# A change to a kernel

A Trainium2 kernel in Tile. Each change is traced through the code before it is run; then its result is given, and at the end why.

## The inputs

From the reference program:

~~~python
D_MODEL = 1024
BATCH = 1
SEQ = 2048
DEPTH = 1
HEAD_DIM = 64
MIX_WIDTH = D_MODEL
ATTN_HEADS = 6
ATTN_KV_HEADS = 2
ATTN_GROUP = ATTN_HEADS // ATTN_KV_HEADS
ATTN_WIDTH = ATTN_HEADS * HEAD_DIM
ATTN_KV_WIDTH = ATTN_KV_HEADS * HEAD_DIM
WINDOW = 128
BLOCK_Q = 128
N_BUCKETS = 32
MAX_EXACT = N_BUCKETS // 2
MAX_DISTANCE = WINDOW
RWKV_HEADS = 6
RWKV_HEAD_DIM = 64
RWKV_WIDTH = RWKV_HEADS * RWKV_HEAD_DIM
D_DECAY_LORA = 32
D_AAA_LORA = 32
D_MV_LORA = 16
D_GATE_LORA = 64
RWKV_SHIFT_COLS = 3 * RWKV_WIDTH + D_DECAY_LORA + D_AAA_LORA + D_GATE_LORA
MEM_TOKENS = 256
MEM_HEADS = 4
MEM_WIDTH = MIX_WIDTH - ATTN_WIDTH - RWKV_WIDTH
IN_BASE = ATTN_WIDTH + 2 * ATTN_KV_WIDTH + RWKV_SHIFT_COLS + MEM_WIDTH
D_FF = 2816
CONV_WIDTH = 3
EPS = 1e-6
GN_EPS = 64e-5
L2_EPS = 1e-12
kernel_name = "hybrid_swa_rwkv7_memory_convffn"
~~~

The reference program's inputs, by name, type and shape:

~~~text
x: float32 [1, 2048, 1024]
mem: float32 [1, 256, 1024]
rel_bias: float32 [32, 6]
mix_norm_g: float32 [1, 1024]
w_in: float32 [1, 1024, 2176]
w_in_vres: float32 [0, 1024, 16]
attn_q_norm: float32 [1, 64]
attn_k_norm: float32 [1, 64]
attn_sinks: float32 [1, 6]
rwkv_mu: float32 [1, 1280]
rwkv_mu_vres: float32 [0, 16]
rwkv_w0: float32 [1, 384]
rwkv_w2: float32 [1, 32, 384]
rwkv_a0: float32 [1, 384]
rwkv_a2: float32 [1, 32, 384]
rwkv_v0: float32 [0, 384]
rwkv_v2: float32 [0, 16, 384]
rwkv_g2: float32 [1, 64, 384]
rwkv_k_k: float32 [1, 384]
rwkv_k_a: float32 [1, 384]
rwkv_r_k: float32 [1, 6, 64]
rwkv_ln_w: float32 [1, 384]
rwkv_ln_b: float32 [1, 384]
mem_norm_g: float32 [1, 1024]
w_mem_kv: float32 [1, 1024, 512]
mem_q_norm: float32 [1, 64]
mem_k_norm: float32 [1, 64]
w_out: float32 [1, 1024, 1024]
ffn_norm_g: float32 [1, 1024]
w_up: float32 [1, 1024, 5632]
conv_w: float32 [1, 3, 5632]
conv_b: float32 [1, 5632]
w_down: float32 [1, 2816, 1024]
~~~

## The kernel

This version passes the check below. Parts that the changes do not touch are left out, as marked.

~~~python
import heapq
import math
import re
from contextlib import ExitStack, contextmanager
import numpy as np
import concourse.bass as bass
from concourse import mybir
F32 = mybir.dt.float32
F32R = mybir.dt.float32r
I32 = mybir.dt.int32
AF = mybir.ActivationFunctionType
ALU = mybir.AluOpType
AX = mybir.AxisListType
PSUM = bass.MemoryType.PSUM
P = 128
SEQ = 2048
D = 1024
KC = D // P
NT = SEQ // P
BLK = 512
NB = SEQ // BLK
TPB = BLK // P
# ... lines 23 to 44 left out
class View:
# ... lines 46 to 49 left out
    def __getitem__(self, idx):
        idx = idx if isinstance(idx, tuple) else (idx,)
        shape, box = [], []
        for d, n in enumerate(self.shape):
            i = idx[d] if d < len(idx) else slice(None)
            if isinstance(i, slice):
# ... lines 56 to 61 left out
    def rearrange(self, pat, **kw):
        lhs, rhs = ([g.strip("()").split() for g in re.findall(r"\([^)]*\)|\S+", s)] for s in pat.split("->"))
        size = dict(kw)
        for g, n in zip(lhs, self.shape):
            free = [x for x in g if x not in size]
            for x in free:
                size[x] = n // math.prod(size[y] for y in g if y != x)
        return self._to(("rearrange", (pat,), kw), [math.prod(size[x] for x in g) for g in rhs])
    def bitcast(self, dt):
        return self._to(("bitcast", (dt,), {}), self.shape, dt=dt)
    def unsqueeze(self, i):
        return self._to(("unsqueeze", (i,), {}), self.shape[:i] + (1,) + self.shape[i:])
    def broadcast_to(self, shape):
        return self._to(("broadcast_to", (shape,), {}), shape)
    def ap(self, off, pattern):
        return self._to(("ap", (off, pattern), {}), [n for _, n in pattern])
# ... lines 78 to 84 left out
        self.pool, self.shape, self.dt, self.name, self.tag, self.bufs = pool, shape, dt, name, tag, bufs
# ... lines 86 to 92 left out
    def __init__(self, name, bufs, space=None, side=None):
        self.name, self.bufs, self.space, self.side = name, bufs, space, side
        self.rings, self.users, self.obj = {}, [], None
    def tile(self, shape, dt, name, tag=None, bufs=None):
        t = Tile_(self, shape, dt, name, tag, bufs or self.bufs)
        return View(t, (), shape, tuple((0, n) for n in shape), dt)
class Op:
    __slots__ = ("eng", "fn", "a", "k", "dur", "lat", "deps", "succ", "n", "ready", "start", "end", "low", "level", "order", "head", "boost")
class Recorder:
# ... lines 102 to 111 left out
    def pool(self, name, bufs, space=None, side=None):
# ... lines 113 to 131 left out
    def add(self, eng, fn, a, k):
# ... lines 133 to 137 left out
        for v, w in [(v, False) for v in ins] + [(v, True) for v in outs]:
            t = v.t
            o.deps.add(t.pool.op)
# ... lines 141 to 144 left out
            for p, b, pw in t.log:
                if (w or pw) and p is not o and all(x0 < y1 and y0 < x1 for (x0, x1), (y0, y1) in zip(b, box)):
                    o.deps.add(p)
# ... lines 148 to 294 left out
class Engine_:
    def __init__(self, rec, name):
        self.rec, self.name = rec, name
    def __getattr__(self, fn):
        return lambda *a, **k: self.rec.add(self.name, fn, a, k)
# ... lines 300 to 315 left out
def cost(eng, fn, a, k):
# ... lines 317 to 338 left out
    if eng == "gpsimd":
        if k.get("op") == ALU.pow:
# ... lines 341 to 347 left out
class K:
# ... lines 349 to 351 left out
    def consts(self):
        nc, tc, a = self.nc, self.tc, self.a
        p = self.rec.pool("const", 1)
        self.cp = p
        c = p.tile([P, CSTW], F32, name="cst")
        nc.sync.dma_start(out=c[:, 0:P], in_=a["cst"][:, 0:P])
        nc.sync.dma_start(out=c[:, P:], in_=a["cst"][:, P:])
        self.c = {n: c[:, o:o + w] for n, (o, w) in CST.items()}
        pp = p.tile([P, PPW], F32, name="pp")
        nc.sync.dma_start(out=pp, in_=a["pp"])
        self.pp = {n: pp[:, o:o + w] for n, (o, w) in PPC.items()}
        self.ident = self.c["ident"]
        self.mh = self.cp.tile([P, 10], F32, name="mh")
        nc.vector.memset(self.mh, -0.5)
        self.one = self.cp.tile([P, 1], F32, name="one")
        nc.vector.memset(self.one, 1.0)
    def bcast(self, tile, vec, n):
        self.nc.sync.dma_start(out=tile, in_=bass.AP(vec.tensor, 0, [[0, P], [1, n]]))
    def setup(self, p, r):
        nc, a = self.nc, self.a
        v = nc.vector
        self.lnw = p.tile([P, 384], F32, name="lnw")
        self.bcast(self.lnw, a["rwkv_ln_w"], 384)
        self.lnb = p.tile([P, 384], F32, name="lnb")
        self.bcast(self.lnb, a["rwkv_ln_b"], 384)
        self.sink = p.tile([P, 6], F32, name="sink")
        self.bcast(self.sink, a["attn_sinks"], 6)
        self.w2 = p.tile([98, 384], F32R, name="w2")
        self.a2 = p.tile([96, 384], F32R, name="a2")
        self.g2 = [p.tile([P, 384], F32R, name=f"g2{n}") for n in "hl"]
        sel = self.c["sel"]
        for dst, src, n in ((self.w2, a["w2p"], 98), (self.a2, a["a2p"], 96)):
            raw, hi, lo = [r.tile([P, 384], F32R if k else F32, name="uv", bufs=4)[0:n] for k in range(3)]
            nc.sync.dma_start(out=raw, in_=src)
            self.split_in(raw, hi, lo)
            nc.vector.tensor_scalar(out=raw, in0=hi.bitcast(F32), scalar1=sel[0:n, 0:1], scalar2=None, op0=ALU.mult)
            nc.vector.scalar_tensor_tensor(out=dst, in0=lo.bitcast(F32), scalar=sel[0:n, 1:2], in1=raw,
                                           op0=ALU.mult, op1=ALU.add)
        raw = r.tile([P, 384], F32, name="uv", bufs=4)
        nc.sync.dma_start(out=raw, in_=a["g2p"])
        self.split_in(raw, *self.g2)
        pp = self.pp
        self.nkk = p.tile([P, 3], F32, name="nkk")
        v.tensor_scalar(out=self.nkk, in0=pp["k_k"], scalar1=-1.0, scalar2=None, op0=ALU.mult)
        self.hka = p.tile([P, 3], F32, name="hka")
        v.tensor_scalar(out=self.hka, in0=pp["k_a"], scalar1=0.5, scalar2=None, op0=ALU.mult)
        self.oka = p.tile([P, 3], F32, name="oka")
        v.tensor_scalar(out=self.oka, in0=pp["k_a"], scalar1=-0.5, scalar2=1.0, op0=ALU.mult, op1=ALU.add)
        self.ha0 = p.tile([P, 3], F32, name="ha0")
        v.tensor_scalar(out=self.ha0, in0=pp["a0"], scalar1=0.5, scalar2=None, op0=ALU.mult)
        self.ga = p.tile([P, 1], F32, name="ga")
        v.scalar_tensor_tensor(out=self.ga, in0=pp["gq"], scalar=0.125, in1=pp["gk"], op0=ALU.mult, op1=ALU.mult)
        self.gm = p.tile([P, 1], F32, name="gm")
        v.scalar_tensor_tensor(out=self.gm, in0=pp["gmq"], scalar=0.125, in1=pp["gmk"], op0=ALU.mult, op1=ALU.mult)
        self.om = p.tile([P, 10], F32, name="om")
        v.tensor_scalar(out=self.om, in0=pp["mu"], scalar1=-1.0, scalar2=1.0, op0=ALU.mult, op1=ALU.add)
        self.carry = [p.tile([P, 10], F32, name=f"carry{n}") for n in range(2)]
        nc.vector.memset(self.carry[0], 0.0)
        self.rsb = p.tile([P, NT, 10], F32, name="rsb")
# ... lines 411 to 417 stand in the diff
        for t in self.S + self.ND + [self.TD] + self.X:
            nc.gpsimd.memset(t, 0.0)
    def bias_table(self, ps, p):
        nc, a, ts = self.nc, self.a, p["t"]
        rb = p["x"].tile([33, 6], F32, name="rb", bufs=1)
        nc.vector.memset(rb[32:33], 1.0)
        nc.sync.dma_start(out=rb[0:32], in_=a["rel_bias"])
        oh = p["r"].tile([33, 384], F32, name="oh", tag="bkt", bufs=4)
        nc.sync.dma_start(out=oh, in_=a["oneh"])
        t = ps.tile([P, 512], F32, name="pb", tag="ip")
        nc.tensor.matmul(t[0:6, 0:384], rb, oh, start=True, stop=True)
        s = p["r"].tile([6, 384], F32, name="bs", tag="bkt", bufs=4)
        nc.vector.tensor_copy(out=s, in_=t[0:6, 0:384])
        d = self.dp.tile([6, 384], F32, name="bias_d")
        nc.sync.dma_start(out=d, in_=s)
        ex = p["r"].tile([P, P], F32, name="ex", tag="bkt", bufs=4)
        nc.sync.dma_start(out=ex, in_=a["exch"])
        yield
        for q in range(3):
            tb = p["r"].tile([P, 2, 256], F32, name="tb", tag="ar", bufs=2)
            nc.sync.dma_start(out=tb, in_=d.ap(2 * q * 384, [[1, P], [384, 2], [1, 256]]))
            t = ps.tile([P, 512], F32, name="pb2", tag="ip")
            nc.tensor.matmul(t, ex, tb.rearrange("p h k -> p (h k)"), start=True, stop=True)
            o = p["r"].tile([P, 512], F32, name="tbo", tag="ar", bufs=2)
            nc.vector.tensor_copy(out=o, in_=t)
            self.later(self.dbias[:, q * 512:(q + 1) * 512], o)
    def split_in(self, raw, hi, lo):
        self.nc.scalar.copy(out=hi, in_=raw)
        self.nc.vector.tensor_tensor(out=lo, in0=raw, in1=hi.bitcast(F32), op=ALU.subtract)
        return hi, lo
    def piece(self, wp, src, q, n=(4, 4), raw=None, pre="w"):
        if raw is None:
            raw = wp.tile([P, 512], F32, name=pre + "raw", bufs=n[0])
        self.nc.sync.dma_start(out=raw, in_=src[:, q * 512:(q + 1) * 512])
        return self.split_in(raw, *(wp.tile([P, 512], F32R, name=pre + k, bufs=n[1]) for k in ("hi", "lo")))
    def kept(self, wp, d, c, q, b, make, n):
        if b == 0:
            w = make()
            for i, t in enumerate(w):
                d[c, q, i] = self.dp.tile([P, 512], F32, name=f"dw{c}_{q}_{i}")
                self.nc.sync.dma_start(out=d[c, q, i], in_=t.bitcast(F32))
            return w
        w = [wp.tile([P, 512], F32R, name="w" + s, bufs=n) for s in ("hi", "lo")]
        for i, t in enumerate(w):
            self.nc.sync.dma_start(out=t.bitcast(F32), in_=d[c, q, i])
        return w
    def weights(self, wp, src, n=(4, 4), pre="w"):
        return [self.piece(wp, src, q, n, None, pre) for q in range(2)]
    def later(self, o, i):
        self.nc.sync.dma_start(out=o, in_=i)
    def rms(self, xt, xp, junk):
        nc = self.nc
        ss = xp.tile([P, 1], F32, name="ss", bufs=4)
        nc.scalar.activation(out=junk, in_=xt, func=AF.Square, accum_out=ss)
        nc.vector.tensor_scalar(out=ss, in0=ss, scalar1=1.0 / D, scalar2=1e-6, op0=ALU.mult, op1=ALU.add)
        rs = xp.tile([P, 1], F32, name="rs", bufs=8)
        nc.gpsimd.tensor_tensor(out=rs, in0=ss, in1=self.mh[:, 0:1], op=ALU.pow)
        return rs
    def x_rms(self, p, src):
        xt = p["x"].tile([P, D], F32, name="xt", bufs=2)
        self.nc.sync.dma_start(out=xt, in_=src)
        return self.rms(xt, p["x"], self.tp.tile([P, D], mybir.dt.bfloat16, name="vt", tag="vt", bufs=1))
    def first(self, p, ps, hh, hl):
# ... lines 481 to 483 left out
        for t in range(TPB):
            xt = (p["x"].tile([P, D], F32, name="xt", bufs=2) if t < 2 else
                  p["r"].tile([P, 12, P], F32, name="x0", tag="gmk", bufs=2)
                  .rearrange("p a b -> p (a b)")[:, 0:D])
            nc.sync.dma_start(out=xt, in_=self.a["x"][t * P:(t + 1) * P])
            rs = self.rms(xt, p["x"], self.tp.tile([P, D], mybir.dt.bfloat16, name="vt", tag="vt", bufs=1))
            nc.vector.scalar_tensor_tensor(out=xt, in0=xt, scalar=rs, in1=g, op0=ALU.mult, op1=ALU.mult)
            for q in range(2):
                tp = ps.tile([P, 512], F32, name="tp", tag="ip")
                for k in range(4):
                    kc = 4 * q + k
                    nc.tensor.transpose(tp[:, k * P:(k + 1) * P], xt[:, kc * P:(kc + 1) * P], self.ident)
                k, c = slice(4 * q, 4 * q + 4), slice(t * P, (t + 1) * P)
                self.split_in(tp.rearrange("p (k t) -> p k t", k=4), hh[:, k, c], hl[:, k, c])
    def x_bcast(self, p, ps, rss):
        n = len(rss) * P
        tp = ps.tile([P, 512], F32, name="tps", tag="ip")
        for t, rs in enumerate(rss):
            self.nc.tensor.transpose(tp[:, t * P:(t + 1) * P], rs.broadcast_to([P, P]), self.ident)
        bc = p["x"].tile([P, BLK], F32, name="xb", bufs=1)[:, :n]
        self.nc.scalar.copy(out=bc, in_=tp[:, :n])
# ... lines 505 to 516 left out
    def proj(self, ps, w, hh, hl, tag):
        out = ps.tile([P, 512], F32, name="mm", tag=tag)
        with self.rec.group():
            for kc in range(KC):
                s = slice((kc % 4) * P, (kc % 4 + 1) * P)
                wh, wl = w[kc // 4]
                self.mm3(out, wh[:, s], wl[:, s], hh[:, kc], hl[:, kc], kc == 0, kc == KC - 1)
        return out
    def stats(self, ps, sq, out):
# ... lines 526 to 529 left out
        self.nc.vector.reduce_sum(out=out, in_=tp.rearrange("p (t h d) -> p t h d", t=n, h=2), axis=AX.X)
# ... lines 531 to 536 left out
    def memory(self, p, ps):
        nc, a, ts, rp = self.nc, self.a, p["t"], p["r"]
        dv, rec = nc.vector, self.rec
        rec.boost = BOOST
        hs = []
        for q in range(4):
# ... lines 543 to 551 left out
            sq = rp.tile([P, 768], F32, name="mq", tag="ar", bufs=2)[:, 0:512] if q else rp.tile([P, 512], F32, name="ma", tag="bk", bufs=1)
            nc.scalar.activation(out=sq, in_=raw.rearrange("p k t -> p (k t)"), func=AF.Square)
            if q:
                dv.tensor_tensor(out=acc, in0=acc, in1=sq, op=ALU.add)
# ... lines 556 to 558 left out
        def product(c):
# ... lines 560 to 562 left out
            for kc in range(KC):
                q, k = kc // 2, kc % 2
                s = slice((kc % 4) * P, (kc % 4 + 1) * P)
                self.mm3(o, w[kc // 4][0][:, s], w[kc // 4][1][:, s], hs[q][0][:, k], hs[q][1][:, k],
                         kc == 0, kc == KC - 1)
            return o
        os_ = [product(0), product(1)]
        st = ps.tile([P, 512], F32, name="mst", tag="ip")
        for t in range(2):
            for k in range(2):
                nc.tensor.matmul(st[:, t:t + 1], acc[:, k * 256 + t * P:k * 256 + (t + 1) * P], self.one, start=k == 0, stop=k == 1)
        r = rp.tile([P, 2], F32, name="mr", tag="mst0", bufs=1)
        dv.tensor_scalar(out=r, in0=st[:, 0:2], scalar1=1.0 / D, scalar2=1e-6, op0=ALU.mult, op1=ALU.add)
        rs = rp.tile([P, 2], F32, name="ms", tag="mst1", bufs=1)
        nc.gpsimd.tensor_tensor(out=rs, in0=r, in1=self.mh[:, 0:2], op=ALU.pow)
        bc = self.x_bcast(p, ps, [rs[:, t:t + 1] for t in range(2)])
        for c in range(4):
            o = os_[c] if c < 2 else product(c)
            if c > 1:
                vs.append(rp.tile([P, 256], F32, name="mr", tag="bkt", bufs=4))
            dv.tensor_tensor(out=km[:, c] if c < 2 else vs[-1], in0=o, in1=bc, op=ALU.mult)
        rec.boost = 0
        yield
        r2s = []
        for c in range(2):
            sq = rp.tile([P, 256], F32, name="msq", tag="ar", bufs=2)
            nc.scalar.activation(out=sq, in_=km[:, c], func=AF.Square)
            s = rp.tile([P, 2, 2], F32, name="mst", tag=f"mst{c}", bufs=1)
            self.stats(ps, sq, s)
            r2s.append(s)
            tp = ps.tile([P, 512], F32, name="tpm", tag="ip")
            for t in range(2):
                nc.tensor.transpose(tp[:, t * P:(t + 1) * P], vs[c][:, t * P:(t + 1) * P], self.ident)
            v = rp.tile([P, 256], F32, name="mv", tag="bkt", bufs=4)
            dv.tensor_copy(out=v, in_=tp[:, :256])
            self.later(self.dvm[:, :, c * P:(c + 1) * P], v.rearrange("p (t c) -> p t c", t=2))
        yield
        for c in range(2):
            bc = self.spread(p, ps, self.rstd2(p, r2s[c], 2, True, "m"), 2)
            k = km[:, c]
            dv.scalar_tensor_tensor(out=k, in0=k, scalar=self.gm, in1=bc[:, :256], op0=ALU.mult, op1=ALU.mult)
            for i, r in enumerate(self.halves(ts, k, 256)):
                self.later(self.dkm[i, c], r.bitcast(F32))
    def load_kv(self, kv):
        nc = self.nc
        self.bias = kv.tile([P, 6, 256], F32, name="bias")
        nc.sync.dma_start(out=self.bias.rearrange("p h k -> p (h k)"), in_=self.dbias)
        km = kv.tile([P, 2, 2, 2, 256], F32R, name="km")
        for r in range(2):
            nc.sync.dma_start(out=km[64 * r:64 * r + 64].bitcast(F32).rearrange("p a b c k -> p (a b c) k"),
                                in_=self.dkm.rearrange("a b (c d) k -> d (a b c) k", d=64))
        self.km = km
        self.vm = kv.tile([P, 2, 256], F32, name="vm")
        nc.sync.dma_start(out=self.vm, in_=self.dvm)
    def rstd2(self, p, sums, n, mean, sfx=""):
        nc = self.nc
        s = p["t"].tile([P, TPB, 2], F32, name="s2" + sfx, bufs=2)
        if mean:
            nc.vector.tensor_scalar(out=s[:, :n], in0=sums, scalar1=1.0 / 64, scalar2=1e-6, op0=ALU.mult, op1=ALU.add)
        else:
            nc.vector.tensor_scalar(out=s[:, :n], in0=sums, scalar1=1e-24, scalar2=None, op0=ALU.max)
        r = p["t"].tile([P, TPB, 2], F32, name="r2" + sfx, bufs=2)
# ... lines 625 to 644 stand in the diff
        nc.vector.tensor_copy(out=w[:, :n].rearrange("p t (h d) -> p t h d", h=2),
                              in_=r2[:, :n].unsqueeze(3).broadcast_to([P, n, 2, 64]))
        bc = ps.tile([P, 512], F32, name="bc", tag="ip")
        for t in range(n):
            nc.tensor.transpose(bc[:, t * P:(t + 1) * P], w[:, t], self.ident)
        return bc
    def ip(self, p, ps, side, x_done):
        nc, a, tc = self.nc, self.a, self.tc
        seq = [(b, c) for b in range(NB) for c in ORDER]
        posts = {}
        hh = p["h"].tile([P, KC, BLK], F32R, name="hh")
        hl = p["h"].tile([P, KC, BLK], F32R, name="hl")
        def x_trans(b):
            for kc in range(KC):
                xk = self.x_scale(p, a["xT"][kc * P:(kc + 1) * P, b * BLK:(b + 1) * BLK], bcs[b], self.pp["gx"][:, kc:kc + 1])
                self.split_in(xk, hh[:, kc], hl[:, kc])
        bcs, rss = {}, []
        def ahead(g, q):
            if g + 1 < len(seq):
                w.setdefault(g + 1, []).append(self.kept(p["w"], self.dwi, seq[g + 1][1], q, seq[g + 1][0],
                                                         lambda: self.piece(p["w"], a["w_ip"][seq[g + 1][1]], q, WB), WB[1]))
        mem, bt = self.memory(p, ps), self.bias_table(ps, p)
        next(mem)
        self.first(p, ps, hh, hl)
        self.setup(p["p1"], p["r"])
        w = {0: [self.kept(p["w"], self.dwi, seq[0][1], q, 0, lambda: self.piece(p["w"], a["w_ip"][seq[0][1]], q, WB), WB[1])
                 for q in range(2)]}
        n = len(ORDER)
        self.ones_row(p)
        for g, (b, c) in enumerate(seq):
            k = g % n
            if g < 9:
                next(mem if g < 2 else bt, None)
            ahead(g, 0)
            if 8 <= k < 12 and b + 1 < NB:
                t = (b + 1) * TPB + k - 8
                rss = rss * (k > 8) + [self.x_rms(p, a["x"][t * P:(t + 1) * P])]
            if k == 13 and b + 1 < NB:
                bcs[b + 1] = self.x_bcast(p, ps, rss)
            o = self.proj(ps, w.pop(g), hh, hl, "mm" if g % 2 or b == NB - 1 else "po")
            ahead(g, 1)
            for q in (g - 2, g - 1):
                if q in posts:
                    next(posts[q], None)
            posts[g] = self.post(b, c, o, p, ps)
            next(posts[g], None)
            if k == n - 1 and b + 1 < NB:
                x_trans(b + 1)
                if b + 2 == NB:
                    x_done()
            side(g)
        for q in (len(seq) - 2, len(seq) - 1, len(seq) - 1):
            next(posts[q], None)
    def halves(self, pool, x, n=BLK):
        return self.split_in(x, *(pool.tile([P, BLK], F32R, name=s, bufs=1)[:, :n] for s in ("qhi", "qlo")))
    def post(self, b, c, o, p, ps):
        nc, a, dv, ts = self.nc, self.a, self.nc.vector, p["t"]
# ... lines 702 to 709 left out
        if CH_R <= c <= CH_L:
# ... lines 711 to 717 left out
            nc.scalar.copy(out=new, in_=o[:, BLK - 1:BLK])
            s = ts.tile([P, BLK], F32, name=name, bufs=2)
            dv.scalar_tensor_tensor(out=s[:, 1:], in0=o[:, 0:BLK - 1], scalar=mu, in1=r1[:, 1:], op0=ALU.mult, op1=ALU.add)
            dv.scalar_tensor_tensor(out=s[:, 0:1], in0=old, scalar=mu, in1=r1[:, 0:1], op0=ALU.mult, op1=ALU.add)
        if c == CH_L:
            nc.scalar.activation(out=s[0:32], in_=s[0:32], func=AF.Tanh)
            nc.scalar.activation(out=s[64:128], in_=s[64:128], func=AF.Tanh, scale=0.5)
            dv.tensor_scalar(out=s[64:128], in0=s[64:128], scalar1=0.5, scalar2=0.5, op0=ALU.mult, op1=ALU.add)
            hi, lo = self.halves(ts, s)
            c = slice(b * BLK, (b + 1) * BLK)
# ... lines 728 to 732 left out
            nc.scalar.copy(out=self.lo[0:32], in_=hi[32:64].bitcast(F32))
            dv.tensor_copy(out=self.lo[32:64], in_=lo[32:64].bitcast(F32))
            nc.scalar.copy(out=self.lo[64:96], in_=hi[32:64].bitcast(F32))
            return
        if CH_K <= c < CH_V:
# ... lines 738 to 749 left out
            s2 = self.rstd2(p, stat(sq), TPB, False)
            yield
            bc = self.spread(p, ps, s2, TPB)
            dv.scalar_tensor_tensor(out=s, in0=s, scalar=self.nkk[:, j:j + 1], in1=bc, op0=ALU.mult, op1=ALU.mult)
            store(self.drk, 3 + j, s)
            dv.scalar_tensor_tensor(out=th, in0=th, scalar=1.0, in1=s, op0=ALU.add, op1=ALU.mult)
# ... lines 756 to 763 left out
        elif c == CH_KA:
# ... lines 765 to 769 left out
            s2 = self.rstd2(p, stat(sq), TPB, True)
            yield
            bc = self.spread(p, ps, s2, TPB)
# ... lines 773 to 777 left out
        elif CH_V <= c < CH_L or c == CH_VA:
            if c == CH_VA:
                j = 3
                s = ts.tile([P, BLK], F32, name="sh", bufs=2)
                nc.scalar.copy(out=s, in_=o)
# ... lines 783 to 787 left out
            if j < 3:
                heads = lambda x: x.rearrange("p (t h d) -> p t h d", t=TPB, h=2)
                mean = ts.tile([P, TPB, 2], F32, name="vm", bufs=2)
                dv.reduce_sum(out=mean, in_=heads(tp), axis=AX.X)
                dv.tensor_scalar(out=mean, in0=mean, scalar1=1.0 / 64, scalar2=None, op0=ALU.mult)
                dv.tensor_tensor(out=heads(vt), in0=heads(tp), in1=mean.unsqueeze(3).broadcast_to([P, TPB, 2, 64]),
                                 op=ALU.subtract)
                bv = ts.tile([P, BLK], F32, name="sh", bufs=2)
                dv.tensor_tensor(out=bv.rearrange("p (t h d) -> p t h d", t=TPB, h=2),
                                 in0=tp.rearrange("p (t h d) -> p t h d", t=TPB, h=2),
                                 in1=self.bon[:, t0:t0 + TPB, 2 * j:2 * j + 2].unsqueeze(3).broadcast_to([P, TPB, 2, 64]),
                                 op=ALU.mult)
                bt = bv.rearrange("p (t c) -> p t c", t=TPB)
                dv.tensor_tensor(out=bt, in0=bt, op=ALU.add,
                                 in1=self.lnb[:, j * P:(j + 1) * P].unsqueeze(1).broadcast_to([P, TPB, P]))
                self.later(self.dbv[b * BLK:(b + 1) * BLK, j * P:(j + 1) * P].rearrange("(t p) c -> p t c", p=P), bt)
            else:
                nc.scalar.copy(out=vt, in_=tp)
            self.later(self.dv[b * BLK:(b + 1) * BLK, j * P:(j + 1) * P].rearrange("(t p) c -> p t c", p=P),
                       vt.rearrange("p (t c) -> p t c", t=TPB))
        else:
# ... lines 809 to 817 left out
            dv.tensor_scalar(out=sb[:, :, 2 * i:2 * i + 2], in0=stat(sq), scalar1=1.0 / 64, scalar2=1e-6,
                             op0=ALU.mult, op1=ALU.add)
            if i == 4:
                nc.gpsimd.tensor_tensor(out=sb, in0=sb,
                                        in1=self.mh[:, 0:10].unsqueeze(1).broadcast_to([P, TPB, 10]), op=ALU.pow)
    def load_a(self, i, p):
        nc, at = self.nc, p["a"]
# ... lines 825 to 842 left out
        nc, rp = self.nc, p["r"]
# ... lines 844 to 847 left out
        nc, rp = self.nc, p["r"]
# ... lines 849 to 855 left out
        nc, rp = self.nc, p["r"]
# ... lines 857 to 861 left out
    def attention(self, p, ps):
        nc, dv, at = self.nc, self.nc.vector, p["a"]
        small = lambda name, n: at.tile([P, n], F32, name=name, bufs=2)
        va = None
        for i in range(NT):
# ... lines 867 to 871 left out
            def logits(out, c, hh, ks, lo):
                for w in range(2):
                    nc.tensor.matmul(out[:, lo:], q[:, hh, c], ks(w), start=w == 0, stop=w == 1,
                                     skip_group_check=True)
            def window(hh):
                lg = at.tile([P, 3, 256], F32, name="lg", bufs=3)
                for js in ((0, 1), (2,)):
                    pl = ps.tile([P, 512], F32, name="pl", tag="ip")
                    for j in js:
                        o = pl[:, (j % 2) * 256:(j % 2 + 1) * 256]
                        logits(o, j, hh, lambda w: kt[:, lo // P:, 2 * w + hh], lo)
                        dv.scalar_tensor_tensor(out=lg[:, j, lo:], in0=o[:, lo:],
                                                scalar=self.rsb[:, i, 2 * j + hh:2 * j + hh + 1],
                                                in1=self.bias[:, j + 3 * hh, lo:], op0=ALU.mult, op1=ALU.add)
                m, nm, es, den = (small(n, 3) for n in ("m", "nm", "es", "den"))
                dv.reduce_max(out=m, in_=lg[:, :, lo:], axis=AX.X)
                sk = self.sink[:, 3 * hh:3 * hh + 3]
# ... lines 889 to 895 left out
                dv.tensor_tensor(out=den, in0=den, in1=es, op=ALU.add)
# ... lines 897 to 901 left out
            def values(hh, lg, po):
                for w in ws:
# ... lines 904 to 907 left out
                    nc.scalar.copy(out=pt[:, :384], in_=tp[:, :384])
                    nc.tensor.matmul(po[64 * hh:64 * hh + 64, :384], vts[w][:, 64 * hh:64 * hh + 64], pt[:, :384],
                                     start=w == ws[0], stop=w == 1, skip_group_check=True)
            def memory(j):
# ... lines 912 to 916 left out
                dv.reduce_max(out=mm, in_=pl.rearrange("p (h k) -> p h k", h=2), axis=AX.X)
# ... lines 918 to 926 left out
            def mem_values(j, e, pm):
# ... lines 928 to 933 left out
                nc.scalar.copy(out=pt, in_=tp)
# ... lines 935 to 940 left out
            def finish(o, n, first):
                cat = at.tile([P, 3, P], F32, name="cat", bufs=1)
                nc.scalar.copy(out=cat[:, :n], in_=o[:, :n * P].rearrange("p (j t) -> p j t", j=n))
# ... lines 944 to 961 left out
    def rwkv_front(self, i, p, ps, st):
        nc, dv = self.nc, self.nc.vector
        rp = p["r"]
# ... lines 965 to 970 left out
        dv.tensor_scalar(out=sg, in0=sg, scalar1=0.5, scalar2=0.5, op0=ALU.mult, op1=ALU.add)
        pc = ps.tile([P, 512], F32, name="pc", tag="f")
        for j in range(3):
            nc.tensor.matmul(pc[:, j * 130:(j + 1) * 130], sg[:, j * P:(j + 1) * P], self.c["tri"], start=True, stop=True)
        ep = rp.tile([P, 3, 2, 65], F32, name="ep", bufs=1)
        em = rp.tile([P, 3, 2, 65], F32, name="em_", bufs=1)
        pcv = pc[:, :390].rearrange("p (j c t) -> p j c t", j=3, c=2)
        nc.scalar.activation(out=ep, in_=pcv, func=AF.Exp)
        nc.scalar.activation(out=em, in_=pcv, func=AF.Exp, scale=-1.0)
        gam = rp.tile([P, 2, 3], F32, name="gam", bufs=5)
        f["gam"] = gam
        el = rp.tile([P, 3], F32, name="el", bufs=3)
        dv.tensor_copy(out=el, in_=ep[:, :, 1, 64])
        dv.tensor_tensor(out=gam[:, 0], in0=ep[:, :, 0, 64], in1=em[:, :, 1, 0], op=ALU.mult)
        if "gam" in st:
            dv.tensor_tensor(out=st["gam"][:, 1], in0=st["el"], in1=em[:, :, 0, 0], op=ALU.mult)
        st["gam"], st["el"] = gam, el
        f["e"] = ep, em
        return f
    def rwkv_front_g(self, i, f, p, ps, st):
        nc, dv = self.nc, self.nc.vector
        rp = p["r"]
        ep, em = f.pop("e")
        rr = st["rr", i]
        f["ar"] = ar = rp.tile([P, 3, 2, 2, 64], F32, name="ar", bufs=2)
        bk = rp.tile([P, 3, 2, 2, 64], F32, name="bk", bufs=1)
        rv = rr.rearrange("p (q j) (c t) -> p q j c t", q=4, c=2)
        for c in range(2):
            dv.tensor_tensor(out=ar[:, :, c, 0], in0=rv[:, 1, :, c], in1=ep[:, :, c, 0:64], op=ALU.mult)
            dv.tensor_tensor(out=ar[:, :, c, 1], in0=rv[:, 0, :, c], in1=ep[:, :, c, 1:65], op=ALU.mult)
            dv.scalar_tensor_tensor(out=bk[:, :, c, 0], in0=rv[:, 3, :, c], scalar=-0.5, in1=em[:, :, c, 1:65],
                                    op0=ALU.mult, op1=ALU.mult)
            dv.tensor_tensor(out=bk[:, :, c, 1], in0=rv[:, 2, :, c], in1=em[:, :, c, 1:65], op=ALU.mult)
        f["gm"] = gm = rp.tile([P, 12, P], F32, name="gmk", bufs=2)
        mk = self.c["mask"].unsqueeze(1).broadcast_to([P, 3, P])
        for c in range(2):
            gv = gm[:, 6 * c:6 * c + 6].rearrange("p (j h) t -> p h j t", h=2)
            pgs = [ps.tile([P, 512], F32, name="pg", tag="f") for _ in range(2)]
            for j in range(3):
                for hh in range(2):
                    nc.tensor.matmul(pgs[hh][:, j * P:(j + 1) * P],
                                     bk[64 * hh:64 * hh + 64, j, c].rearrange("p a t -> p (a t)"),
                                     ar[64 * hh:64 * hh + 64, j, c].rearrange("p a t -> p (a t)"), start=True, stop=True)
            for hh in range(2):
                dv.tensor_tensor(out=gv[:, hh], in0=pgs[hh][:, :384].rearrange("p (a b) -> p a b", a=3), in1=mk,
                                 op=ALU.mult)
        f["bkt"] = []
        for c in range(2):
            bkt = rp.tile([P, 384], F32, name="bkt", bufs=4)
            f["bkt"].append(bkt)
            tp = ps.tile([P, 512], F32, name="tpb", tag="f")
            for j in range(3):
                nc.tensor.transpose(tp[:, j * P:(j + 1) * P], bk[:, j, c].rearrange("p a t -> p (a t)"), self.ident)
            nc.scalar.copy(out=bkt, in_=tp[:, :384])
        nbd = self.dp.tile([24, 1024], F32, name=f"nbd{i}")
        for q in range(2):
            nc.sync.dma_start(out=nbd[12 * q:12 * q + 12].rearrange("y (s t) -> s y t", s=32),
                              in_=gm[32 * q:32 * q + 32, :, 32 * q:32 * q + 32])
        nb = rp.tile([96, 32, 32], F32, name="nb", bufs=1)
        nc.sync.dma_start(out=nb.rearrange("y s t -> y (s t)"),
# ... lines 1031 to 1037 stand in the diff
        for s in range(31):
            nj, w = s // 4 + 1, 31 - s
            dv.tensor_tensor(out=tmp[:, :nj, :w], in0=x[:, :nj, s:s + 1].broadcast_to([96, nj, w]),
                            in1=nb[:, s:s + 1, s + 1:].broadcast_to([96, nj, w]), op=ALU.mult)
            dv.tensor_tensor(out=x[:, :nj, s + 1:], in0=x[:, :nj, s + 1:], in1=tmp[:, :nj, :w], op=ALU.add)
        xbd = self.dp.tile([96, 256], F32, name=f"xbd{i}")
        nc.sync.dma_start(out=xbd, in_=x.rearrange("p j t -> p (j t)"))
        f["xbd"] = xbd
    def rwkv_front_b(self, i, f, p, ps, st):
        nc, dv = self.nc, self.nc.vector
        rp, xbd = p["r"], f["xbd"]
        xa = rp.tile([P, 6, 32], F32, name="xa", bufs=2)
        for g in range(4):
            nc.sync.dma_start(out=xa[g:P:4], in_=xbd.ap(6144 * g, [[32, 32], [1024, 6], [1, 32]]))
# ... lines 1052 to 1058 stand in the diff
        p1 = ps.tile([P, 512], F32, name="p1", tag="ch")
        for k in range(3):
            for r in (slice(0, 64), slice(64, 128)):
                nc.tensor.matmul(p1[r, k * 32:(k + 1) * 32], nd[r, k, r], xT[r, k], start=True, stop=True)
        for g in range(4):
            r = slice(32 * g, 32 * g + 32)
            nc.scalar.copy(out=td[r, :, r], in_=p1[r, 0:96].rearrange("p (k t) -> p k t", k=3))
        px = ps.tile([P, 512], F32, name="px", tag="ch")
        for k in range(3):
            for r in (slice(0, 64), slice(64, 128)):
                nc.tensor.matmul(px[r, k * 32:(k + 1) * 32], td[r, k, r], xa[r, 3 + k], start=True, stop=True)
        for g in range(4):
            r = slice(32 * g, 32 * g + 32)
            nc.scalar.copy(out=xt[0:32, g:12:4, 32:64], in_=px[r, 0:96].rearrange("p (k t) -> p k t", k=3))
    def rwkv_chain(self, i, f, p, ps, st):
        nc, dv = self.nc, self.nc.vector
        rp = p["r"]
        f["uv"] = st["uv", i]
        y = rp.tile([P, 384], F32, name="y", bufs=1)
        for c in range(2):
            n = 2 * i + c
            S, Sn = self.S[n % 2], self.S[(n + 1) % 2]
            uv, gm, ar, bkt = f["uv"][c], f["gm"][:, 6 * c:6 * c + 6], f["ar"], f["bkt"][c]
            xt, qa = f["xt"][:, 6 * c:6 * c + 6], rp.tile([64, 384], F32, name="qa", bufs=1)
            pq = ps.tile([P, 512], F32, name="pq", tag="ch")
            for h in range(6):
# ... lines 1085 to 1092 stand in the diff
            for h in range(6):
                r = 64 * (h % 2)
                nc.tensor.matmul(pu[r:r + 64, h * 64:(h + 1) * 64], xt[:, h], qa[:, h * 64:(h + 1) * 64],
                                 start=True, stop=True)
            for hh in range(2):
                v = lambda t, r: t[r:r + 64, :384].rearrange("p (j h d) -> p h j d", j=3, h=2)[:, hh]
                nc.scalar.copy(out=v(uv, 0), in_=v(pu, 64 * hh))
            if n < 2 * NT - 1:
                pS = ps.tile([P, 512], F32, name="pS", tag="ch")
                for h in range(6):
                    r = 64 * (h % 2)
# ... lines 1104 to 1114 stand in the diff
                                 uv[r, h * 64:(h + 1) * 64], start=False, stop=True, skip_group_check=True)
            nc.scalar.copy(out=y[64 * c:64 * c + 64], in_=pq[64:128, :384])
        f["y"] = y
    def rwkv_norm(self, i, f, p, ps, st):
        nc, dv = self.nc, self.nc.vector
        rp = p["r"]
        (lgd, bv), y = st["lr", i], f["y"]
        v6 = lambda t: t.rearrange("p (h d) -> p h d", h=6)
        sq = rp.tile([P, 384], F32, name="ysq", bufs=1)
        nc.scalar.activation(out=sq, in_=y, func=AF.Square)
# ... lines 1125 to 1131 stand in the diff
                                    op0=ALU.mult, op1=ALU.mult)
        dv.tensor_tensor(out=y, in0=y, in1=bv, op=ALU.add)
        pg = ps.tile([P, 512], F32, name="pgt", tag="ch")
        for k in range(2):
            nc.tensor.matmul(pg[:, :384], lgd, self.g2[k], start=k == 0, stop=k == 1)
        dv.tensor_tensor(out=y, in0=y, in1=pg[:, :384], op=ALU.mult)
        tp = ps.tile([P, 512], F32, name="tpy", tag="ch")
        for j in range(3):
            nc.tensor.transpose(tp[:, j * P:(j + 1) * P], y[:, j * P:(j + 1) * P], self.ident)
        cat = rp.tile([P, 384], F32, name="catb", tag="ysq", bufs=1)
        nc.scalar.copy(out=cat, in_=tp[:, :384])
        self.later(self.dcat[i][:, 3:6], cat.rearrange("p (j t) -> p j t", j=3))
    def outproj(self, p, ps):
        nc, a, dv, op = self.nc, self.a, self.nc.vector, p["o"]
        ch = op.tile([P, KC, BLK], F32R, name="ch", bufs=1)
        cl = op.tile([P, KC, BLK], F32R, name="cl", bufs=1)
        for b in range(NB):
            col = slice(b * BLK, (b + 1) * BLK)
            for kc in range(KC):
                raw = op.tile([P, TPB, P], F32, name="cr", bufs=3)
                nc.sync.dma_start(out=raw, in_=self.dcat[b * TPB:(b + 1) * TPB, :, kc, :].rearrange("t p c -> p t c"))
                self.split_in(raw.rearrange("p t c -> p (t c)"), ch[:, kc], cl[:, kc])
            ss = op.tile([P, BLK], F32, name="ss", bufs=1)
            for m in range(KC):
                xk = op.tile([P, BLK], F32, name="xk", bufs=3)
                nc.sync.dma_start(out=xk, in_=a["xT"][m * P:(m + 1) * P, col])
                w = [self.kept(op, self.dwo, m, q, b, lambda: self.piece(op, a["w_op"][m], q, (3, 4)), 4) for q in range(2)]
                o = self.proj(ps, w, ch, cl, "mm" if m % 2 or b < OPB else "po")
                dv.tensor_tensor(out=xk, in0=o, in1=xk, op=ALU.add)
                nc.sync.dma_start(out=self.dx2[m, :, col], in_=xk)
                sq = op.tile([P, BLK], F32, name="sq", bufs=2) if m else ss
                nc.scalar.activation(out=sq, in_=xk, func=AF.Square)
                if m:
                    dv.tensor_tensor(out=ss, in0=ss, in1=sq, op=ALU.add)
            st = ps.tile([P, 512], F32, name="st2", tag="mm")
            for t in range(TPB):
                nc.tensor.matmul(st[:, t:t + 1], ss[:, t * P:(t + 1) * P], self.one, start=True, stop=True)
            s = op.tile([P, TPB], F32, name="s", bufs=2)
            dv.tensor_scalar(out=s, in0=st[:, 0:TPB], scalar1=1.0 / D, scalar2=1e-6, op0=ALU.mult, op1=ALU.add)
            r = op.tile([P, TPB], F32, name="r", bufs=2)
            nc.gpsimd.tensor_tensor(out=r, in0=s, in1=self.mh[:, 0:TPB], op=ALU.pow)
            tp = ps.tile([P, 512], F32, name="tpr", tag="mm")
            nc.tensor.transpose(tp[0:TPB, 0:P], r, self.ident)
            rt = op.tile([TPB, P], F32, name="rt", bufs=2)
            nc.scalar.copy(out=rt, in_=tp[0:TPB, 0:P])
            nc.sync.dma_start(out=self.drs[b], in_=rt)
    def combined(self, lo, hi, tile):
        dv = self.nc.vector
        b11, b12, b21, b22 = lo[:, :BLK], lo[:, BLK:], hi[:, :BLK], hi[:, BLK:]
        t1, t2, t4 = (tile() for _ in range(3))
        dv.tensor_tensor(out=t1, in0=b12, in1=b11, op=ALU.subtract)
        dv.tensor_tensor(out=t2, in0=b22, in1=t1, op=ALU.subtract)
        dv.tensor_tensor(out=b12, in0=b22, in1=b12, op=ALU.subtract)
        dv.tensor_tensor(out=t4, in0=b21, in1=t2, op=ALU.subtract)
        return b11, b21, t2, t1, b12, b22, t4
    def to_dram(self, dst, lo, hi, tile):
        for m, t in enumerate(self.combined(lo, hi, tile)):
            self.nc.sync.dma_start(out=dst[m], in_=t)
# ... lines 1190 to 1208 left out
    def operands(self, w1, w2, src):
# ... lines 1210 to 1226 left out
        s1 = sub(a21, a22, ALU.add)
        s2 = sub(s1, a11)
        yield put(s2, w1, WA)
        yield put(s1, w1, WA)
        yield put(sub(a11, a21), w2, WBB)
        yield put(sub(a12, s2), w2, WBB)
        yield put(a22, w2, WBB)
    def seven(self, ps, w, slots, nk, use):
        x, y, z = (ps.tile([P, BLK], F32, name="u" + t, tag=t) for t in ("f", "ch", "ip"))
        for i, o in enumerate((x, z, x, y, x, y, x)):
            (wh, wl), (h, l) = next(w), slots[i]
            with self.rec.group():
                for k in range(nk):
                    s = slice(k * P, (k + 1) * P)
# ... lines 1241 to 1244 left out
    def ffn_up(self, j, slots, w1, w2, up, ps):
        nc, a, dv = self.nc, self.a, self.nc.vector
# ... lines 1247 to 1249 left out
        us = [up.tile([P, HALF + 2], F32, name="ub", bufs=UB) for _ in cs]
        for u, c in zip(us, cs):
            dv.tensor_copy(out=u[:, 0:2], in_=self.ucar[:, c])
        lo, hi = slice(2, 2 + BLK), slice(2 + BLK, 2 + HALF)
        k = {}
        def use(i, o):
            if i in (0, 2, 3):
                k[i] = up.tile([P, BLK], F32, name="kt", bufs=TB)
                nc.scalar.copy(out=k[i], in_=o)
            if i == 1:
                dv.tensor_tensor(out=us[0][:, lo], in0=o, in1=k[0], op=ALU.add)
            elif i == 4:
                dv.tensor_tensor(out=us[1][:, hi], in0=o, in1=k[3], op=ALU.add)
            elif i == 5:
                dv.tensor_tensor(out=us[0][:, hi], in0=o, in1=k[2], op=ALU.add)
            elif i == 6:
                nc.scalar.copy(out=us[1][:, lo], in_=o)
        self.seven(ps, self.operands(w1, w2, lambda i, q: a["w_up"][cs[i]][:, q * 512:(q + 1) * 512]), slots, 4, use)
        r = []
        for u, c in zip(us, cs):
# ... lines 1270 to 1272 left out
            for d in (1, 0):
                dv.scalar_tensor_tensor(out=uc, in0=u[:, d:HALF + d], scalar=cw[:, c, d:d + 1], in1=uc, op0=ALU.mult,
                                        op1=ALU.add)
# ... lines 1276 to 1278 left out
        dv.tensor_tensor(out=g, in0=g, in1=v, op=ALU.mult)
        return g
    def ffn_down(self, i, k0, nk, slots, w1, w2, ps, acc):
        lo, hi = slice(0, BLK), slice(BLK, HALF)
        m1, m2 = acc[:, i], acc[:, i + 4]
        to = [(m1[:, lo],), (m1[:, lo],), (m1[:, hi],), (m2[:, hi],), (m2[:, hi],), (m1[:, hi],), (m2[:, lo],)]
        def use(s, o):
            for c in to[s]:
                self.nc.vector.tensor_tensor(out=c, in0=o, in1=c, op=ALU.add)
        self.seven(ps, self.operands(w1, w2, lambda c, q: self.a["w_down"][i + 4 * c][:, (k0 + nk * q) * P:(k0 + nk * (q + 1)) * P]),
                   slots, nk, use)
    def feed_forward(self, ps):
# ... lines 1291 to 1314 left out
        for half in range(2):
            col = slice(half * HALF, (half + 1) * HALF)
# ... lines 1317 to 1328 left out
    def run(self):
# ... lines 1330 to 1335 left out
        self.dv = dp.tile([SEQ, 512], F32, name="dv_")
# ... lines 1337 to 1344 left out
        self.dg = [[dp.tile([7, P, BLK], F32, name=f"dg{h}_{k}") for k in range(NFC // 2)] for h in range(2)]
# ... lines 1346 to 1355 left out
            def tile(s_, shape, dt, name, tag):
                return pss[tag].tile(shape, dt, name=name, tag=tag)
# ... lines 1358 to 1391 left out
        def side(g):
            for _ in range(starts.get(g, 0)):
                next(rw, None)
            if atn and (g - 52) * 72 // 16 >= 0:
                for _ in range((g - 51) * 72 // 16 - (g - 52) * 72 // 16):
# ... lines 1397 to 1411 left out
        for _ in rw:
# ... lines 1413 to 1419 left out
        hp, rp = pool("h2", 1), pool("fr0", 1)
# ... lines 1421 to 1431 left out
def consts_np():
# ... lines 1433 to 1439 left out
    for ch in range(2):
        for j in range(65):
            t = j - 1
            for s in range(64):
                tri[64 * ch + s, 65 * ch + j] = -C0 * (float(s <= t) - float(s <= 31))
# ... lines 1445 to 1466 left out
def layout(i):
# ... lines 1468 to 1471 left out
    r["xT"], r["memT"] = r["x"].T, g["mem"].reshape(256, D).T
# ... lines 1473 to 1492 left out
    put("mu", g["rwkv_mu"][0].reshape(10, P).T)
    put("k_k", g["rwkv_k_k"][0].reshape(3, P).T)
    put("k_a", g["rwkv_k_a"][0].reshape(3, P).T)
    put("r_k", g["rwkv_r_k"][0].reshape(3, P).T)
    put("a0", g["rwkv_a0"][0].reshape(3, P).T)
    for n, k in (("gq", "attn_q_norm"), ("gk", "attn_k_norm"), ("gmq", "mem_q_norm"), ("gmk", "mem_k_norm")):
        put(n, np.tile(g[k][0], 2)[:, None])
    put("gx", np.concatenate([g["mix_norm_g"][0].reshape(KC, P).T, g["mem_norm_g"][0].reshape(KC, P).T], axis=1))
    put("gf", g["ffn_norm_g"][0].reshape(KC, P).T)
    put("cw", g["conv_w"][0].reshape(3, 2 * NFC, P).transpose(2, 1, 0))
    put("cb", g["conv_b"][0].reshape(2 * NFC, P).T)
# ... lines 1504 to 1511 left out
def kernel(**inputs):
# ... lines 1513 to 1523 left out
    return np.ascontiguousarray(np.asarray(r.results[0]["out0"]).T).reshape(1, SEQ, D)
~~~

## The check

Each version is built for the chip and then run in the instruction-level simulator with its race detector on. The run must end, and the outputs must be finite and agree with the reference within bounds. A version can fail by a data race, a semaphore race, a deadlock, NaN or inf, wrong values, a read of memory that it has not written, or a refusal by the build. The simulator fills memory that was never written with NaN and refuses most reads of bytes that still belong to an earlier tile. Tile gives a tile its slot at its first write; tiles of one tag take their slots in the order in which the code first writes them, while other ready work may be reordered; a deadlock over slots is found when the kernel is built. The race detector takes semaphore waits and drains, with what follows from them, as order. Queue order serves between TensorE's matmuls and transposes, except in the row-tile case below; on another engine it does not order a compute instruction's write after an earlier compute instruction's read, whatever the distance. It also counts as data races, when nothing orders them, two engines on one PSUM bank and 32-partition quadrant, reads included; two matmuls from different row tiles of one tiling mode into one bank and quadrant; and two Pool instructions in which different Q7 cores both read or both write the same 16 partitions, the cores being counted from each operand's start partition. A wait on an engine's compute instruction covers its earlier compute instructions. Most reads of SBUF or PSUM bytes last written under another tensor's name are refused, padding included.

## Change 1, to the kernel above

~~~diff
--- before.py
+++ after.py
@@ -411,7 +411,7 @@
         self.bon = p.tile([P, NT, 6], F32, name="bon")
     def setup_b(self, p):
         nc = self.nc
-        self.S = [p.tile([P, 3, P], F32, name=f"S{i}") for i in range(2)]
+        self.S = [p.tile([P, 3, 64], F32, name=f"S{i}") for i in range(2)]
         self.ND = [p.tile([P, 3, P], F32, name=f"ND{i}") for i in range(1)]
         self.TD = p.tile([P, 3, P], F32, name="TD")
         self.X = [p.tile([64, 12, 64], F32, name=f"X{i}") for i in range(2)]
@@ -625,20 +625,6 @@
         nc.gpsimd.tensor_tensor(out=r[:, :n], in0=s[:, :n], in1=self.mh[:, 0:2 * n].rearrange("p (a b) -> p a b", b=2),
                                 op=ALU.pow)
         return r
-    def rsqrt(self, pool, x, n):
-        dv = self.nc.vector
-        i = pool.tile([P, n], I32, name="rq_i", bufs=2)
-        y = pool.tile([P, n], F32, name="rq_y", bufs=2)
-        t = pool.tile([P, n], F32, name="rq_t", bufs=2)
-        h = pool.tile([P, n], F32, name="rq_h", bufs=2)
-        dv.tensor_scalar(out=i, in0=x.bitcast(I32), scalar1=1, scalar2=None, op0=ALU.logical_shift_right)
-        dv.tensor_scalar(out=y.bitcast(I32), in0=i, scalar1=-1.0, scalar2=float(0x5F3759DF), op0=ALU.mult, op1=ALU.add)
-        dv.tensor_scalar(out=h, in0=x, scalar1=-0.5, scalar2=None, op0=ALU.mult)
-        for _ in range(3):
-            dv.tensor_tensor(out=t, in0=h, in1=y, op=ALU.mult)
-            dv.tensor_tensor(out=t, in0=t, in1=y, op=ALU.mult)
-            dv.scalar_tensor_tensor(out=y, in0=t, scalar=1.5, in1=y, op0=ALU.add, op1=ALU.mult)
-        return y
     def spread(self, p, ps, r2, n):
         nc = self.nc
         w = p["t"].tile([P, TPB, P], F32, name="wide", tag="vt", bufs=1)
@@ -1031,7 +1017,7 @@
                           in_=nbd.ap(0, [[0, 4], [1024, 24], [1, 1024]]))
         nd = self.ND[0]
         for g in range(4):
-            dv.tensor_copy(out=nd[32 * g:32 * g + 32, :, 32 * g:32 * g + 32], in_=gm[0:32, g:12:4, 32:64])
+            nc.gpsimd.tensor_copy(out=nd[32 * g:32 * g + 32, :, 32 * g:32 * g + 32], in_=gm[0:32, g:12:4, 32:64])
         x = rp.tile([96, 8, 32], F32, name="xinv", bufs=2)
         nc.scalar.copy(out=x, in_=self.c["x0"][0:96].rearrange("p (j t) -> p j t", j=8))
         tmp = rp.tile([96, 8, 32], F32, name="xtmp", bufs=1)
@@ -1052,7 +1038,7 @@
         f["xt"] = xt = self.X[i % 2]
         for q in range(2):
             for g in range(4):
-                nc.scalar.copy(out=xt[32 * q:32 * q + 32, g:12:4, 32 * q:32 * q + 32], in_=xa[32 * g:32 * g + 32, 3 * q:3 * q + 3])
+                nc.gpsimd.tensor_copy(out=xt[32 * q:32 * q + 32, g:12:4, 32 * q:32 * q + 32], in_=xa[32 * g:32 * g + 32, 3 * q:3 * q + 3])
         xT = rp.tile([P, 3, 32], F32, name="xT", bufs=2)
         dv.transpose(out=xT.rearrange("p a b -> p (a b)"), in_=xa[:, 0:3].rearrange("p a b -> p (a b)"))
         nd, td = self.ND[0], self.TD
@@ -1085,8 +1071,9 @@
                 m = P if h == 0 else 64
                 nc.tensor.matmul(pq[0:m, h * 64:(h + 1) * 64], gm[64:128, h, 0:m], uv[64:128, h * 64:(h + 1) * 64],
                                  start=h == 0, stop=False, skip_group_check=True)
-            for j in range(3):
-                nc.tensor.matmul(pq[:, j * P:(j + 1) * P], ar[:, j, c].rearrange("p a t -> p (a t)"), S[:, j],
+            for h in range(6):
+                r = slice(64 * (h % 2), 64 * (h % 2) + 64)
+                nc.tensor.matmul(pq[:, h * 64:(h + 1) * 64], ar[r, h // 2, c].rearrange("p a t -> p (a t)"), S[r, h // 2],
                                  start=False, stop=True, skip_group_check=True)
             nc.scalar.copy(out=qa, in_=pq[0:64, :384])
             pu = ps.tile([P, 512], F32, name="pu", tag="ch")
@@ -1104,11 +1091,8 @@
                     nc.tensor.matmul(pS[r:r + 64, h // 2 * 64:(h // 2 + 1) * 64], bkt[:, h * 64:(h + 1) * 64],
                                      uv[:, h * 64:(h + 1) * 64], start=True, stop=True)
                 sv = pS[:, :192].rearrange("p (j k) -> p j k", j=3)
-                for hh in range(2):
-                    r, k = slice(64 * hh, 64 * hh + 64), slice(64 * hh, 64 * hh + 64)
-                    dv.tensor_tensor(out=Sn[r, :, k], in0=sv[r], in1=S[r, :, k], op=ALU.add)
-                    dv.tensor_tensor(out=Sn[r, :, k], in0=Sn[r, :, k],
-                                     in1=f["gam"][r, c].unsqueeze(2).broadcast_to([64, 3, 64]), op=ALU.mult)
+                dv.tensor_tensor(out=Sn, in0=sv, in1=S, op=ALU.add)
+                dv.tensor_tensor(out=Sn, in0=Sn, in1=f["gam"][:, c].unsqueeze(2).broadcast_to([P, 3, 64]), op=ALU.mult)
             for h in range(6):
                 r = slice(0, P if h else 64)
                 nc.tensor.matmul(pq[64:128, h * 64:(h + 1) * 64], gm[r, h, 64:128],
@@ -1125,7 +1109,8 @@
         s2 = rp.tile([P, 6], F32, name="s2", bufs=3)
         dv.reduce_sum(out=s2, in_=v6(sq), axis=AX.X)
         dv.tensor_scalar(out=s2, in0=s2, scalar1=1.0 / 64, scalar2=64e-5, op0=ALU.mult, op1=ALU.add)
-        s3 = self.rsqrt(rp, s2, 6)
+        s3 = rp.tile([P, 6], F32, name="s3", bufs=2)
+        nc.gpsimd.tensor_tensor(out=s3, in0=s2, in1=self.mh[:, 0:6], op=ALU.pow)
         for h in range(6):
             d = slice(64 * h, 64 * h + 64)
             dv.scalar_tensor_tensor(out=y[:, d], in0=y[:, d], scalar=s3[:, h:h + 1], in1=self.lnw[:, d],
~~~

### Trace

1. The hunks in order.
- `setup_b`: `self.S` goes from [128, 3, 128] to [128, 3, 64], both tiles.
- `rsqrt` is removed with its tags `rq_i`, `rq_y`, `rq_t`, `rq_h`.
- `rwkv_front_g`: four copies `gm` to `nd` move from VectorE to GpSimd.
- `rwkv_front_b`: eight copies `xa` to `xt` move from ScalarE to GpSimd.
- `rwkv_chain`: three K=128 matmuls into `pq` (PSUM tag `ch`) become six K=64 matmuls with operands on partitions 0:64 or 64:128.
- `rwkv_chain`: the `Sn` update becomes two full-tile VectorE instructions.
- `rwkv_norm`: `s3` is a new [128, 6] tile, written by a GpSimd `pow` from `s2` and `self.mh`.

2. Does the compact `S` keep the arithmetic? Before, `S[:, j]` was block diagonal: `Sn[r, :, k]` was written only for r = k, and the rest stayed at the memset zero. The old product gave column block `j*128 + 64*hh` from partitions `64*hh` onward. Now h=0 uses `ar[0:64, 0, c]` and `S[0:64, 0]` into columns 0:64. h=3 uses `ar[64:128, 1, c]` and `S[64:128, 1]` into 192:256. h=5 uses `ar[64:128, 2, c]` and `S[64:128, 2]` into 320:384. With h = 2j + hh, `h*64` equals `j*128 + 64*hh`, so the columns agree. The stationary operand is [64, 128], the moving one [64, 64], the output [128, 64]. The sums are the same.

3. First read of `S`. `for t in self.S + self.ND + [self.TD] + self.X: nc.gpsimd.memset(t, 0.0)` still covers both tiles, so `self.S[0]` is written under its own name before n=0 reads it. `pS` is written at `pS[r:r + 64, h // 2 * 64:(h // 2 + 1) * 64]` for six h, which fills [128, 192], exactly `sv`. The add has one PSUM input and one SBUF input. The multiply reads `f["gam"][:, c]`, [128, 3], broadcast to [128, 3, 64]; both SBUF inputs start at partition 0. For n=31 the block is skipped by `if n < 2 * NT - 1`, so the unwritten `gam[:, 1]` of the last tile stays unread.

4. The `nd` copies on GpSimd come first in the flow of a tile, in `rwkv_front_g` at i=0. Both operands are in SBUF. The partitions are:
- g=0: reads `gm[0:32]` at indices 0, 4, 8, writes `nd[0:32]`.
- g=1: reads `gm[0:32]` at 1, 5, 9, writes `nd[32:64]`.
- g=2, g=3: the same partitions read, `nd[64:96]` and `nd[96:128]` written.

Do different Q7 cores read or write the same 16 partitions in two of these? The cores are counted from each operand's start partition. All four read `gm` from partition 0, so core 0 takes 0:16 and core 1 takes 16:32 each time. The four writes fall on disjoint partition ranges. Among these four the Pool rule is not met.

5. The neighbours of those copies on GpSimd. The setup memset wrote `nd` from partition 0, so core 2 wrote 32:48, which g=1 writes with core 0. These overlap in bytes as write after write on one tile, a dependency that Tile tracks, and `gm` reaches GpSimd only through a VectorE wait much later. Across tiles, copy g always writes the same partitions with the same cores, and the TensorE read `nd[r, k, r]` stands between. Nothing certain shows here.

6. The `xt` copies, eight in a row, `xt` [64, 12, 64] and `xa` [128, 6, 32].
- q=0, g=0: reads `xa[0:32, 0:3]`, writes `xt[0:32, 0:12:4, 0:32]`.
- q=0, g=3: reads `xa[96:128, 0:3]`, writes `xt[0:32, 3:12:4, 0:32]`.
- q=1, g=0: reads `xa[0:32, 3:6]`, writes `xt[32:64, 0:12:4, 32:64]`.
- q=1, g=3: reads `xa[96:128, 3:6]`, writes `xt[32:64, 3:12:4, 32:64]`.

Every write to `xt[0:32]` starts at 0 and every write to `xt[32:64]` starts at 32. Every read of `xa[32g:32g+32]` starts at 32g. The same 16 partitions of each tile are therefore always served by the same counted core. The Trainium skill page "GPSIMD Engine Reference" warns that consecutive Pool instructions are no barrier between cores, but none of these copies reads what another wrote. Whether the build accepts a Pool copy whose input and output start on different partitions, the Trainium skill does not say; this stays a possible refusal, not a shown one.

7. `s3`. `self.mh` is [128, 10], set by `nc.vector.memset(self.mh, -0.5)`, so columns 0:6 are written. `s2` is at least 64e-5, so the power is finite. All operands start at partition 0 and lie in SBUF. The removed block held only VectorE instructions, which wrote its own tiles and read `s2`; four tags leave while one of 24 bytes by two comes in.

8. The PSUM writes into `pq`, [128, 512] float32, 2048 bytes a partition, one bank. The row tile follows from the operands' start partition. In code order for i=0, c=0:
- first loop, h=0..5: `gm[64:128, ...]`, `uv[64:128, ...]`, K=64 at row 64.
- new h=0: K=64 at row 0, M=128, output `pq[:, 0:64]`, all four quadrants.
- new h=1: K=64 at row 64, M=128, output `pq[:, 64:128]`, all four quadrants.
- h=2 to 5 alternate rows 0, 64, 0, 64 in the same way.

New h=0 and h=1 have the same shape, so one tiling mode, and different row tiles, and they write one bank on the same quadrants. The old matmuls had K=128 and were not row tiled against anything.

9. Does anything order h=0 and h=1? Their columns are disjoint, and neither reads the other's output. Their inputs `ar` and `S` come from VectorE or the memset, earlier than both, so a wait on these says nothing about h=0 being complete. The overlap test of the recorder only adds edges for overlapping boxes, and part of the recorder is left out. The ScalarE read `nc.scalar.copy(out=qa, in_=pq[0:64, :384])` follows all six. That leaves TensorE queue order, which the check does not accept across row tiles. The Trainium skill page "PSUM — Partial Sum Buffer" states that different row tiles must not reach one bank at the same time, that software has to synchronise them, and that another address in the same bank and quadrant still collides.

10. The kernel's other row-tiled groups differ in the deciding point. `pgs[hh]` gives each row tile its own PSUM tile. `p1[r, ...]` and `px[r, ...]` send each row tile to its own quadrants. The new loop has neither separation: one tile, M=128 for both rows. The pair is a conflict on every schedule, from n=0 onward.

11. Weighing. The values, shapes and first writes hold (steps 2, 3, 7). The Pool copies show no cross-core overlap among themselves; a refusal of the partition shift or a Pool race against another neighbour is possible and would come earlier, but no printed line establishes it. The row-tile pair in `pq` is certain from the printed lines. The forecast is a data race, a PSUM bank conflict between new matmuls h=0 and h=1 in the first `rwkv_chain`.

Verdict before the run: it fails with a data race (chance of passing: 4 in 100).

### Result

The version failed with a data race.

~~~text
PsumBankConflict: PSUM bank conflict (core 0): PE WRITE(pq_2765) and the earlier PE WRITE(pq_2765) both use PSUM bank 2, partitions 0-31, and nothing orders them: the earlier instruction is PE instruction #1012 and engine PE is only synchronized with PE instructions through #1006. PSUM collision: two Tensor Engine matmuls from different row tiles (stationary operands at SBUF partitions 64 and 0, tiling mode 64x128) write the same PSUM bank quadrant (partitions 0-127 and 0-127) without ordering. The PE array runs different row tiles of one tiling mode concurrently; on trn2 this is NRT error 1004 (PSUM_COLLISION) at 4 or more fp32 columns per matmul and silently wrong sums at 1-2 columns.
Prior Instruction I-2766 :  PE Matmult wait:S[Activation_49]>=192 out=[dt.float32@pq_2765_set:[[512, 128], [1, 64]]] in=[dt.float32@uv_2047_set+24576:[[384, 64], [1, 64]], dt.float32@gmk_1669_set+98304:[[1536, 64], [1, 128]]] start_tensor_calc=True stop_tensor_calc=False tile_size=(64, 128) tile_position=(64, 0) 
Current Instruction I-2777 :  PE Matmult out=[dt.float32@pq_2765_set:[[512, 128], [1, 64]]] in=[dt.float32@S0_112_set:[[192, 64], [1, 64]], dt.float32@ar_1506_set:[[768, 64], [1, 128]]] start_tensor_calc=False stop_tensor_calc=True tile_size=(64, 128) tile_position=(0, 0) 
~~~

## Trying a fix

Steps 8 and 9 found the row-tile fault in `pq`, but the message names an earlier pair than their new h=0 and h=1. I-2766 is the first loop's h=0: `gm` and `uv` from partition 64, M=128, position (64, 0). I-2777 is the new h=0: `ar` and `S0` from partition 0, position (0, 0). Both are mode 64x128 in bank 2. PE is synchronized only through #1006, and the earlier write is #1012. The line `r = slice(64 * (h % 2), 64 * (h % 2) + 64)` set it off. A repair must finish all row-64 writes before row 0 begins. Odd heads first, then a ScalarE read of `pq` that covers the even columns, supplies this without another PSUM tile.

~~~diff
--- before.py
+++ after.py
@@ -1071,10 +1071,13 @@
                 m = P if h == 0 else 64
                 nc.tensor.matmul(pq[0:m, h * 64:(h + 1) * 64], gm[64:128, h, 0:m], uv[64:128, h * 64:(h + 1) * 64],
-                                 start=h == 0, stop=False, skip_group_check=True)
-            for h in range(6):
+                                 start=h == 0, stop=True, skip_group_check=True)
+            for h in (1, 3, 5, 0, 2, 4):
+                if h == 0:
+                    nc.scalar.copy(out=qa, in_=pq[0:64, :384])
                 r = slice(64 * (h % 2), 64 * (h % 2) + 64)
                 nc.tensor.matmul(pq[:, h * 64:(h + 1) * 64], ar[r, h // 2, c].rearrange("p a t -> p (a t)"), S[r, h // 2],
                                  start=False, stop=True, skip_group_check=True)
-            nc.scalar.copy(out=qa, in_=pq[0:64, :384])
+            even = lambda t: t[0:64, :384].rearrange("p (j h d) -> p h j d", j=3, h=2)[:, 0]
+            nc.scalar.copy(out=even(qa), in_=even(pq))
             pu = ps.tile([P, 512], F32, name="pu", tag="ch")
             for h in range(6):
~~~

The first `qa` copy waits for the six `gm` matmuls and heads 1, 3, 5, all on row 64. Heads 0, 2, 4 overwrite bytes it read, so they wait for it, and the second copy refreshes their columns. No tile is added. The later `gm[r, h, 64:128]` matmuls follow through `uv`. Remaining risks are a Pool race that the first fault hid and left-out recorder rules; accumulating after `stop=True` is already done in the last loop. Passing is likely. Chance of passing: 77 in 100.

The patched version passed the check.

The run confirms that the row-tile conflict in `pq` is gone; the patched version was not run on a chip. The patch cures it, keeping compact `S` and the Pool copies. It copies the even columns of `qa` twice. `stop=True` in the first loop was not tested alone. "A repair must finish all row-64 writes before row 0 begins" is too strict: a PSUM tile for each row tile, with the two sums added afterwards, would also do (not run). Heads 0, 2, 4 do not "overwrite" the bytes that the first copy read; they add to them, and the wait is the same.

## Why change 1 failed

The PSUM page that step 9 names requires different row tiles to be synchronised on one bank. In the passing kernel the K=128 matmuls had another tiling mode, and the last loop's h=0 has M=64, so first-loop h=0 had no partner. A chip would likely be harmed (not run): that page reports error 1004 from 4 fp32 columns up; these matmuls write 64 each.

The trace in hindsight. The verdict, a data race, was right. The trace had the right loop, bank and rule but not the reported pair; steps 8 and 9 decided it. Step 8 listed the first loop as "K=64 at row 64" without `m = P if h == 0`, which gives that matmul M=128 and the new loop's tiling mode. Step 11 is false in "between new matmuls h=0 and h=1": the first conflict is first-loop h=0 against new h=0. The trace's pair is likely a second conflict, not run alone; the patched version orders it too, since heads 1, 3, 5 come before the first `qa` copy and heads 0, 2, 4 after it. Step 10 left the unchanged K=64 matmuls into `pq` out of its row-tiled groups; first-loop h=0 shares the new loop's PSUM tile and quadrants. Step 9 rested partly on left-out recorder lines. The refusal and the earlier Pool race doubted in steps 6 and 11 did not occur: the patched version passed with those copies, whose chip behaviour is not run.

To carry over. When a change makes a matmul use only some of the array's rows (K of 64 or less), list tile size, row and output quadrants for every matmul into that PSUM bank, the unchanged ones included. Two of one tile size at different rows on the same quadrant need a wait or an explicit drain between them, or a move to one row, another tile size for one of them, separate quadrants or separate PSUM tiles.
